# A change to a kernel

A Trainium2 kernel in raw Bass. Each change is traced through the code before it is run; then its result is given, and at the end why.

## The inputs

From the reference program:

~~~python
D_MODEL = 1024
BATCH = 1
SEQ = 1024
DEPTH = 1
D_MIX = D_MODEL
D_CONV = D_MIX // 2
CONV_GROUPS = 8
D_GLA = D_MIX - D_CONV
GLA_HEADS = 4
HEAD_V = D_GLA // GLA_HEADS
HEAD_K = HEAD_V // 2
D_GLA_K = GLA_HEADS * HEAD_K
GATE_RANK = 16
GATE_NORMALIZER = 16.0
CHUNK = 64
D_FF = 2816
CONV_WIDTH = 3
EPS = 1e-6
SPLIT_SIZES = (D_CONV, D_CONV, D_CONV,
               D_GLA_K, D_GLA_K, D_GLA, D_GLA,
               GATE_RANK, GATE_RANK)
D_IN = sum(SPLIT_SIZES)
N_MIXERS = 2
RMS_EPS = 1e-6
MLA_HEADS = 8
QK_NOPE_DIM = 128
QK_ROPE_DIM = 64
V_HEAD_DIM = 128
Q_LORA_RANK = 384
KV_LORA_RANK = 256
ROPE_THETA = 10000.0
Q_BLOCK = 128
MLA_WIDTH = MLA_HEADS * V_HEAD_DIM
MLA_QK_DIM = QK_NOPE_DIM + QK_ROPE_DIM
MLA_IN_WIDTH = Q_LORA_RANK + KV_LORA_RANK + QK_ROPE_DIM + MLA_WIDTH
HYENA_WIDTH = D_MODEL
HYENA_ORDER = 2
SHORT_CONV = 3
POS_EMB_DIM = 33
POS_BANDS = (POS_EMB_DIM - 1) // 2
FILTER_HIDDEN = 64
N_DIRS = 2
DECAY_TARGET = 1e-2
FAST_DECAY_PCT = 0.3
def setup_inputs(seed=0):
    out = dict(first_inputs(seed))
    for name, value in second_inputs(seed + 1).items():
        if name != "x":
            out[name + "_2"] = value
    return out
def setup_inputs(seed=0):
    import zlib
    import numpy as np
    out = dict(_drawn_inputs(seed))
    spreads = {}
    factors = {'gate_bias_fwd': 4.613,
     'gate_bias_bwd': 4.299,
     'l0_norm_2': 8.0,
     'l0_q_norm_2': 8.0,
     'l0_kv_norm_2': 8.0,
     'final_norm_2': 5.9}
    for name, (base, spread) in spreads.items():
        noise = np.random.default_rng([zlib.crc32(name.encode()), seed]).standard_normal(out[name].shape)
        drawn = base * np.exp(spread * noise) if base else spread * noise
        out[name] = jnp.asarray(drawn.astype(out[name].dtype))
    for name, factor in factors.items():
        out[name] = (out[name] * factor).astype(out[name].dtype)
    return out
~~~

## The kernel

This version passes the check below. Parts that the changes do not touch are left out, as marked.

~~~python
from contextlib import ExitStack
import concourse.bass as bass
from concourse import mybir
ACT = mybir.ActivationFunctionType
ALU = mybir.AluOpType
AX = mybir.AxisListType
F32 = mybir.dt.float32
F32R = mybir.dt.float32r
U8 = mybir.dt.uint8
P = 128
T = 1024
HT = 512
D = 1024
KT = D // P
TT = T // P
# ... lines 16 to 20 left out
DMA = 16
EPS = 1e-6
MH = 8
ROPE = 64
# ... lines 25 to 29 left out
STG = 2
U_CONV = 13
U_OUT = 25
U_FF = U_OUT + 16
SP = 5
NS = FT - SP
U_SW = U_FF + 2 * SP
U_DOWN = U_SW + 7 * NS
DK = FT // 2
DOWNS = 7 * DK
U_L0 = U_DOWN + DOWNS
# ... lines 41 to 44 left out
BY_ACT = (1, 2, 3, *range(U_OUT + 2, U_L0 + 4), *range(U_L0 + 5, U_L0 + 14))
# ... lines 46 to 53 left out
SW_TAKEN = [(q + back, part) for q in range(SP, FT + 1) for back, part in ((-1, "C22"), (-1, "C12"), (0, "C11"))
            if SP <= q + back < FT]
SW_TAKEN[0:2] = [(SP, "C22"), (SP, "C11")]
# ... lines 57 to 63 stand in the diff
E_CONV = U_CONV
E_OUT = U_OUT
E_L0 = E_OUT + 2 * KT
# ... lines 67 to 76 left out
def block_kernel(nc, xT, w_units, cols, w_gate, cos_t, sin_t, ident_t, mask_t, outT):
    ctx = ExitStack()
    with ctx:
# ... lines 80 to 83 left out
        def over(*tensors):
            with ExitStack() as s:
                return [s.enter_context(nc.sbuf_tensor(*t)) for t in tensors]
        mix = nc.dram_tensor("mix", (12 * P, T), F32, kind="Internal").ap()
        resid1 = nc.dram_tensor("resid1", (KT, P, T), F32, kind="Internal").ap()
        resid2 = nc.dram_tensor("resid2", (KT, P, T), F32, kind="Internal").ap()
# ... lines 90 to 104 left out
        rstd = sb("rstd", [P, T])
# ... lines 106 to 111 left out
        yo, = over(("yo", [P, KT, T], F32))
# ... lines 113 to 122 left out
        pth, ptl, vh, vl, pp = over(
            ("pth", [P, TT, HT], F32R), ("ptl", [P, TT, HT], F32R), ("vh", [P, TT, 2 * P], F32R),
            ("vl", [P, TT, 2 * P], F32R), ("pp", [P, 4, T], F32))
        y3, res = over(("y3", [P, KT, T], F32), ("res", [P, KT, T], F32))
        sb("region2", [P, 16 * T])
        yah, yal, cum, m01, lr, wg = over(
            ("yah", [P, 4, T], F32R), ("yal", [P, 4, T], F32R), ("cum", [P, HEADS, T], F32),
            ("m01", [P, T], F32), ("lr", [P, T], F32), ("wg", [P, HEADS, P], F32))
        spill, _y, sgo, _z, spv, scf, scb = over(
            ("spill", [P, 3, T], F32), ("pad3", [P, 4, T], F32), ("sgo", [P, T], F32), ("pad4", [P, HEADS, T], F32),
            ("spv", [P, NCH, P], F32), ("scf", [P, HT], F32), ("scb", [P, HT], F32))
        _i, rks, rkw = over(("pad15", [P, 4, T], F32), ("rks", [P, KT, 32], F32), ("rkw", [P, KT, 32], F32))
        _w, xr = over(("pad5", [P, 12, T], F32), ("xr", [P, 2, T], F32))
        uu, t3h, t3l, t4l, t1h, t1l, cc = over(
            ("uu", [P, 2, T], F32), ("t3h", [P, 4, HT], F32R), ("t3l", [P, 4, HT], F32R), ("t4l", [P, 4, HT], F32R),
# ... lines 138 to 146 stand in the diff
        _a, _b, knh, knl, rope, qpb = over(
            ("pad6", [P, 4, T], F32), ("pad7", [P, CT, T], F32), ("knh", [P, 2, T], F32R),
# ... lines 149 to 155 left out
        def bank(n):
            return psum[:, n, :]
        def slot(n):
            return psum[:, 2 * n:2 * n + 2, :].rearrange("p a b -> p (a b)")
        def in_slot(n):
            return wh[:, n], wl[:, n]
        EXTRA = ((wx[:, 0], wx[:, 1]), (wx[:, 2], wx[:, 3]))
# ... lines 163 to 167 left out
        SW_PLACES = {"P1": half_slot(2 * SP - 1, 0), "P2": half_slot(2 * SP - 1, 1),
                     "P6": half_slot(2 * SP, 0), "P5": half_slot(2 * SP, 1),
                     "P7": half_slot(2 * SP + 1, 0), "P4": half_slot(2 * SP + 1, 1), "P3": (sw3[:, 0:4], sw3[:, 4:8])}
        T0, T1 = slice(0, HT), slice(HT, T)
# ... lines 172 to 205 left out
        def product_unit(q, kind):
            return U_SW + SW_UNITS.index((q, kind))
        def product_done(q, kind):
            return U_SW + SW_ORDER.index((q, kind)) + 1
        def taken_after(q, part):
            return 2 * SP + SW_TAKEN.index((q, part)) + 1
        def snapped_after(q, n):
            return 3 * (q - SP) + n + 1
        def snap_place(q, n):
            return (root[:, T0], (root[:, T1], rstd[:, T0])[(q - SP) % 2], rstd[:, T1])[n]
        def made(name, piece):
            return 2 * SW_MADE.index(name) + piece + 1
# ... lines 218 to 223 stand in the diff
        def pair_stage(q, s):
            return wstage[:, (U_SW + s) % STG]
        def pair_staged(q, s):
            n = U_SW + 2 * (q - SP) + s
            return w_loaded[n % STG], DMA * (n // STG + 1)
# ... lines 229 to 232 left out
        def ring(u):
            return (u - U_L0 + 1) % RING
        def place(u):
            if u < U_OUT:
                return in_slot(u % RING)
            if u < U_FF + 5:
                return OUT_PLACES[u - U_OUT]
            if u < U_SW:
                return in_slot((u - U_FF + 2) % RING)
            if u < U_DOWN:
                return SW_PLACES[SW_UNITS[u - U_SW][1]]
# ... lines 244 to 250 stand in the diff
                return None
            if U_OUT + 3 <= u < U_OUT + 7:
                return U_OUT
            if u == U_OUT + 7:
                return U_OUT + 1
            if u in (U_OUT + 8, U_OUT + 9):
                return u - 6
            if u in (U_OUT + 10, U_OUT + 11):
                return U_OUT + 1
            if U_OUT + 12 <= u < U_FF + 5:
                return u - DEEP + 1
            if U_FF + 5 <= u < U_FF + 8:
                return u - 3
            if U_SW <= u < U_DOWN:
# ... lines 265 to 268 left out
            if U_DOWN <= u < U_DOWN + 4:
                return product_done(FT - 1, ("P1", "P6", "P5", "P2")[u - U_DOWN])
# ... lines 271 to 277 stand in the diff
        def dram_unit(u):
            return u if u < U_OUT + KT else u - KT if u < U_SW else u - KT - 5 * NS - (DOWNS - FT)
        def down_unit(p):
            return w_units[U_DOWN - KT - 5 * NS + p]
        def left_dram(s):
# ... lines 283 to 288 stand in the diff
            if k < CT:
                return ch[:, PART[k], :], cl[:, PART[k], :]
# ... lines 291 to 293 left out
        def last_out(m, half):
            return bank(7) if m == half == 0 else slot(m % 3)[:, half * HT:half * HT + HT]
# ... lines 296 to 316 left out
        w_loaded = [sem(f"w_loaded{i}") for i in range(STG)]
        w_high, w_split, w_act = sem("w_high"), sem("w_split"), sem("w_act")
        unit_done = sem("unit_done")
        col_in, const_in, tile_in = sem("col_in"), sem("const_in"), [sem(f"tile_in{k}") for k in range(KT)]
        ones_set, m01_set, pad_set = sem("ones_set"), sem("m01_set"), sem("pad_set")
        mask_set = sem("mask_set")
        h_hi, h_lo, sq_ready, sq_used = sem("h_hi"), sem("h_lo"), sem("sq_ready"), sem("sq_used")
        root_ready, rstd_ready, evac = sem("root_ready"), sem("rstd_ready"), sem("evac")
# ... lines 325 to 339 left out
        half_tile, norm_sum = sem("half_tile"), sem("norm_sum")
        xr_in = [[sem(f"xr_in{k}{half}") for half in range(2)] for k in range(2)]
        res_scaled, res_ready, res_out = sem("res_scaled"), sem("res_ready"), sem("res_out")
        sw_sum, sw_hi, sw_lo, sw_snap = sem("sw_sum"), sem("sw_hi"), sem("sw_lo"), sem("sw_snap")
        w_sum, val_taken, halves_done = sem("w_sum"), sem("val_taken"), sem("halves_done")
        up_evac, tap_sum, act_silu, a_mul = sem("up_evac"), sem("tap_sum"), sem("act_silu"), sem("a_mul")
# ... lines 346 to 351 stand in the diff
        y_even, y_odd = sem("y_even"), sem("y_odd")
        rope_in, rope_part, kp_sum, kp_hi, kp_lo = sem("rope_in"), sem("rope_part"), sem("kp_sum"), sem("kp_hi"), sem("kp_lo")
# ... lines 354 to 359 left out
        s_inv, p_ready, t_done, pt_hi, pt_lo = sem("s_inv"), sem("p_ready"), sem("t_done"), sem("pt_hi"), sem("pt_lo")
# ... lines 361 to 363 left out
        half_done, y_scaled = sem("half_done"), sem("y_scaled")
# ... lines 365 to 370 left out
        def wait(eng, s, v):
            if not isinstance(v, int) or v > 0:
                eng.wait_ge(s, v)
        PIECES = (
# ... lines 375 to 381 left out
        AHEAD = ("K0", "K1", "N0", "R0")
        FIRST = ("R0", "N0", "K0", "K1")
        PAIR = len(PIECES[0]) + len(PIECES[1])
        def order_of(pair, par):
            return OPENING if isinstance(pair, int) and pair == par == 0 else PIECES[par]
        def pieces(pair, par, step, place, last):
            base, found = pair * PAIR + (len(AHEAD) + len(PIECES[0]) * par), []
            order = order_of(pair, par)
            for j, (at, where, kind, bk) in enumerate(order):
                if (at, where) == (step, place) and not (last and par and kind in AHEAD):
                    before = max((k + 1 for k in range(j) if order[k][3] == bk), default=bk - 7)
# ... lines 393 to 400 left out
        def _(sync):
            def load(u, s, reuse):
                if reuse is not None:
                    sync.wait_ge(w_split, reuse)
                sync.dma_start(wstage[:, s], w_units[dram_unit(u)]).then_inc(w_loaded[s], DMA)
            load(1, 1, None)
            for b in range(0, KT, 4):
                sync.dma_start(wstage[:, 0, b:b + 4], w_units[dram_unit(2)][:, b:b + 4]).then_inc(w_loaded[0], DMA)
            for k in range(4, KT):
                sync.dma_start(xin[:, k, :], xT[k]).then_inc(tile_in[k], DMA)
            sync.dma_start(rks[:, :, :], w_units[0][:, :, 0:32]).then_inc(rank_in, DMA)
# ... lines 412 to 414 left out
            def load_unit(u):
                load(u, loads(u) % STG, u - STG + 1)
            def load_pair(q):
                sync.wait_ge(w_split, U_SW if q == SP else product_unit(q - 1, "P4") + 1)
                for s in range(2):
                    n = U_SW + 2 * (q - SP) + s
                    sync.dma_start(pair_stage(q, s), w_units[n - KT]).then_inc(w_loaded[n % STG], DMA)
# ... lines 422 to 453 left out
            for h in range(HEADS):
# ... lines 455 to 460 left out
                load_unit(U_CONV + 3 * h + 4)
                load_unit(U_CONV + 3 * h + 5)
                if h + 1 < HEADS:
                    load_q(h + 1)
                load_unit(U_CONV + 3 * h + 6)
# ... lines 466 to 477 stand in the diff
                else:
                    sync.wait_ge(w_split, U_DOWN + s - 4 + 1)
# ... lines 480 to 493 left out
            def load_right(i):
# ... lines 495 to 497 left out
                if n == 0:
                    sync.wait_ge(unit_done, product_done(FT - 1, "P6") if p < 8 else U_DOWN)
                elif n == 1:
                    sync.wait_ge(unit_done, U_DOWN)
# ... lines 502 to 507 left out
                else:
                    sync.wait_ge(unit_done, product_done(FT - 1, "P5") if p < 8 else product_done(FT - 1, "P2"))
# ... lines 510 to 519 stand in the diff
                load_unit(u)
            for q in range(SP, FT):
                load_pair(q)
                if SUMS <= q < SUMS + DK:
                    load_blocks(q - SUMS)
                if SUMS < q <= SUMS + DK:
                    store_sums(q - SUMS - 1)
            load_right(0)
            load_right(1)
            for s in range(DOWNS):
                load_left(s)
                if s + 2 < DK:
# ... lines 532 to 542 stand in the diff
                for k in ((0, 1, 2, 3, 4, 5, 6, 7), (3, 0, 4, 1, 5, 2, 6, 7))[part]:
                    sync.wait_ge(*finished(part, k))
                    sync.dma_start(outT[k, :, PARTS[part]], y3[:, k, PARTS[part]]).then_inc(out_half, DMA)
# ... lines 546 to 550 left out
        def _(pool):
# ... lines 552 to 561 left out
            def split_one(u):
                high, low = place(u)
                if u not in BY_ACT:
# ... lines 565 to 569 left out
                    pool.wait_ge(w_high, u - (u > U_L0 + 4) - sum(v < u for v in BY_ACT))
                else:
                    pool.wait_ge(w_act, BY_ACT.index(u) + 1)
                pool.tensor_tensor(low, stage(u), high.bitcast(F32), ALU.subtract).then_inc(w_split, 1)
            def key_differences(h):
# ... lines 575 to 579 left out
                for rows, last, signal in ((slice(0, CH), CH - 1, to_first), (slice(CH, P), 0, to_last)):
                    pool.tensor_tensor(ko3[rows], c3[rows, :, last:last + 1].to_broadcast([CH, NCH, CH]),
                                       c3[rows], ALU.subtract).then_inc(signal, 1)
# ... lines 583 to 617 left out
            for h in range(HEADS - 1):
                pool.wait_ge(yb_hi, h + 1)
                pool.tensor_tensor(ybl[:, h, :], cum[:, h, :], ybh[:, h, :].bitcast(F32),
                                   ALU.subtract).then_inc(yb_lo, 1)
            for u in range(U_OUT + 3, U_FF + 4):
# ... lines 623 to 634 stand in the diff
            for u in range(U_L0 + 5, NU):
                split_one(u)
            for part in (1, 2):
                t = PARTS[part]
                pool.wait_ge(rstd_ready, 5 + part)
# ... lines 640 to 643 left out
        def _(pe):
# ... lines 645 to 656 left out
            def first_units():
                for k in range(KT):
                    pe.wait_ge(h_hi, k + 1)
                    for u in (1, 2):
                        if k == 0:
                            pe.wait_ge(w_split, u)
# ... lines 663 to 767 left out
            def gla_norm(h):
                pe.wait_ge(osq_ready, h + 1)
                sums(slot(3), sq[:, 0, :]).then_inc(osum_done, 1)
# ... lines 771 to 783 left out
            for c in range(12):
                for k in range(KT):
# ... lines 786 to 788 left out
                    if k == 0:
                        pe.wait_ge(w_split, U_CONV + c + 1)
# ... lines 791 to 797 left out
            def out_half(half, m, ks):
                t = slice(half * HT, half * HT + HT)
                high, low = place(U_OUT + half * KT + m)
                if ks[0] == 0:
                    pe.wait_ge(w_split, U_OUT + half * KT + m + 1)
# ... lines 803 to 828 left out
            def next_layer(n, base, places, emptied, after, sum_bank):
                pe.wait_ge(*emptied(sum_bank))
# ... lines 831 to 837 stand in the diff
                    for k in range(KT):
                        if n == 1 and j == 0:
# ... lines 840 to 851 left out
                for k in range(KT):
                    pe.wait_ge(h_lo, KT + halves_before(n, 1) + k + 1)
# ... lines 854 to 866 left out
            def ff_unit(j, count):
                pe.wait_ge(w_split, count + (U_FF + 1))
                pe.wait_ge(up_evac, count - 3)
                unit(slot(j % 4), (j + 2) % RING, H)
            def fifth_unit(base, rooted, emptied):
                pe.wait_ge(w_split, base + 5)
# ... lines 873 to 880 left out
            for half in range(2):
                for j in (2 * SP - 2, 2 * SP - 1):
                    if not half:
                        pe.wait_ge(w_split, U_FF + j + 1)
# ... lines 885 to 889 left out
                mm.then_inc(halves_done, 1) if not half else None
            def product(q, kind):
                first, second, third = 4 * (q % 2), 4 * (q % 2) + 1, 4 * (q % 2) + 2
                pe.wait_ge(w_split, product_unit(q, kind) + 1)
# ... lines 894 to 904 left out
                high, low = SW_PLACES[kind]
# ... lines 906 to 927 left out
            def down(s):
                f, p = divmod(s, DK)
                high, low = left_place(s)
# ... lines 931 to 969 left out
            def piece(number, kind, bk, out_before, pair, par):
# ... lines 971 to 974 left out
                if bk == 6 and not (isinstance(pair, int) and pair < 0):
                    wait(pe, og_ready, pair * 4 + (2 * par - (1 if kind == "N1" else 0)))
# ... lines 977 to 992 left out
            for j in range(5, len(L0_SLOTS)):
# ... lines 994 to 998 left out
                pe.wait_ge(w_split, U_L0 + j + 1)
# ... lines 1000 to 1003 left out
                if j in (8, 9):
# ... lines 1005 to 1009 left out
                    sums(slot(3), (c_total, root[:, :])[j - 8]).then_inc(csum_done, 1)
            def scores(pair, par, n):
                c = pair * 16 + (8 * par + n)
                g, q = n // 4, slice(n % 4 * P, n % 4 * P + P)
                wait(pe, s_exp, c - 1)
# ... lines 1015 to 1021 left out
                elif n % 4 == 0:
                    wait(pe, piece_out, pair * PAIR + (len(AHEAD) + len(PIECES[0]) * par + (1 if par else 2) * g))
                    pe.wait_ge(qp_lo, pair * 4 + (2 * g + par + 1))
                for half in range(2):
# ... lines 1026 to 1028 left out
                    for m, (a, b) in enumerate(((qnh, knh[:, par]), (qnh, knl[:, par]), (qnl, knh[:, par]),
                                                ((qps, qpb)[par], kph), ((qps, qpb)[par], kpl))):
                        mm = pe.matmul(slot(n % 2)[:, t], a[:, g, q], b[:, t], start=m == 0, stop=m == 4)
                        if (half, m) == (0, 0) and (n == unit_last(pair, par) or (n == 6 and par == 0)):
                            mm.then_inc(unit_done, 1)
                mm.then_inc(s_done, 1)
            def unit_last(pair, par):
                return 4 if isinstance(pair, int) and pair == par == 0 else 3
# ... lines 1037 to 1048 stand in the diff
                for k in range(TT):
                    for m, (w, x) in enumerate(((vh, pth), (vh, ptl), (vl, pth))):
                        mm = pe.matmul(bank(6), w[:, k, e], x[:, k, :], start=k == 0 and m == 0,
                                       stop=k == TT - 1 and m == 2)
# ... lines 1053 to 1061 left out
            def head_pair(pair, first, last):
                for par in range(2):
                    for n in range(8):
                        scores(pair, par, n)
                        before = (pair, 0) if par else (pair - 1, 1)
# ... lines 1067 to 1078 left out
                        if last and (par, n) in FILL_AT:
                            k = FILL_AT.index((par, n))
                            if k == 0:
                                pe.wait_ge(w_split, U_LAST + 1)
# ... lines 1083 to 1089 left out
            def first_heads(m, ks):
                pe.wait_ge(w_split, U_LAST + m + 1)
# ... lines 1092 to 1110 left out
            for m in range(2, KT - 2):
                pe.wait_ge(w_split, U_LAST + m + 1)
# ... lines 1113 to 1134 left out
            for part in range(3):
                t = PARTS[part]
                for m in (KT - 2, KT - 1):
                    if part == 0:
                        pe.wait_ge(w_split, U_LAST + m + 1)
# ... lines 1140 to 1154 left out
        def _(act):
            act.dma_start(col[:, :], cols).then_inc(col_in, DMA)
            for k in range(4):
                act.dma_start(xin[:, k, :], xT[k]).then_inc(tile_in[k], DMA)
            def high_and_square(src, gain, k, t, used, meanwhile=None):
                act.activation(hh[:, k, t], src, ACT.Copy, scale=col[:, gain + k:gain + k + 1]).then_inc(h_hi, 1)
                if meanwhile is not None:
                    weight_high(meanwhile)
# ... lines 1163 to 1173 stand in the diff
                act.wait_ge(half_sum, count)
                take_root(root[:, half * HT:half * HT + HT], bank(n), D, 0, half_root)
            weight_high(1)
# ... lines 1177 to 1180 left out
            weight_high(3)
            act.wait_ge(norm_sum, 1)
            act.wait_ge(ones_set, 1)
            take_root(root[:, :], slot(0), D, 0, root_ready)
            def gate_logs(g):
# ... lines 1186 to 1189 left out
                else:
                    act.wait_ge(rstd_ready, 1)
# ... lines 1192 to 1230 left out
            def conv_high(j):
                act.wait_ge(conv_sum, j * 3 + 3)
                act.activation(yah[:, j, :], conv[:, :], ACT.Copy).then_inc(ya_hi, 1)
# ... lines 1234 to 1451 left out
            for q in range(SP + 1, FT):
# ... lines 1453 to 1460 left out
                early = q < SP + 3
# ... lines 1462 to 1494 left out
            def phase_done(f, m):
                act.wait_ge(*((down_done, 3 * f + m + 1) if m < 3 else (unit_done, U_DOWN + DK * (f + 1))))
            def taken(f, m):
                to = (m, T1) if f == 0 else (4 + m, T0) if f == 1 else (m, T0) if f == 2 else (4 + m, T1)
                phase_done(f, m)
                act.activation(yo[:, to[0], to[1]], bank(down_bank(f, m)), ACT.Copy).then_inc(y_even, 1)
            def squared(half, m):
# ... lines 1502 to 1510 left out
                act.activation(sq[:, m % 2, t] if m else root[:, t], yo[:, m, t], ACT.Square).then_inc(fsq_ready, 1)
            def residual_moved(k):
                residual_tile(2, 0, k, C_L0)
                act.dma_start(resid2[k, :, T0], yo[:, k, T0]).then_inc(res_out, DMA)
                if k + 2 < KT:
                    act.dma_start(xr[:, k % 2, T0], resid1[k + 2, :, T0]).then_inc(xr_in[k % 2][0], DMA)
            for s in range(7, DOWNS):
# ... lines 1518 to 1522 left out
                if s == 2 * DK:
                    act.wait_ge(res_out, 2 * KT * DMA)
                    for j in range(2):
                        act.wait_ge(act_out[j], FT // 2 * DMA)
                    first_residuals(resid1)
# ... lines 1528 to 1532 left out
                if s == 5 * DK + 5:
                    squared(0, 6)
                    squared(0, 7)
# ... lines 1536 to 1557 stand in the diff
            act.dma_start(sint[:, :], sin_t).then_inc(rope_in, DMA)
            for k in range(KT):
                residual_tile(2, 1, k, C_L0)
            norm_root(2, 1, 0)
            weight_high(U_L0 + 5)
            for n in range(CT):
# ... lines 1564 to 1567 left out
                if n >= 2:
                    weight_high(U_L0 + 4 + n)
# ... lines 1570 to 1576 left out
            act.activation(kph[:, :], yo[:, 1, :], ACT.Copy).then_inc(kp_hi, 1)
# ... lines 1578 to 1580 left out
            for n in range(2):
# ... lines 1582 to 1584 left out
                for k in (range(QT), range(QT, CT))[n]:
                    act.wait_ge(c_norm, k + 1)
                    if k == 0:
                        act.wait_ge(res_out, 4 * KT * DMA)
                    act.activation(ch[:, k, :], c_tile(k), ACT.Copy).then_inc(c_hi, 1)
# ... lines 1590 to 1594 left out
            def piece(number, kind, bk, out_before, pair, par):
                if kind[0] == "R":
                    g = int(kind[1])
                    act.wait_ge(qp_sum, pair * 2 + (3 if kind in AHEAD else 2))
                    for q in (qps, qpb):
                        act.activation(q[:, g, :], rope[:, 0, :], ACT.Copy).then_inc(qp_hi, 1)
# ... lines 1601 to 1609 left out
                act.activation(out, bank(bk), ACT.Copy).then_inc(piece_hi, 1)
# ... lines 1611 to 1643 left out
            def head_pair(pair, first, last):
                for par in range(2):
                    before = (pair, 0) if par else (pair - 1, 1)
# ... lines 1647 to 1724 left out
        def _(dve):
# ... lines 1726 to 1833 left out
            def states(h):
# ... lines 1835 to 1837 left out
                for n in range(NCH - 1):
                    for way, rows, c, to in ((0, slice(0, CH), n, n + 1),
# ... lines 1840 to 1842 left out
                        dve.scalar_tensor_tensor(spv[rows, to, :], spv[rows, c, :],
                                                 dec[rows, h % 2, c:c + 1], chunk_kv(c)[rows, :], ALU.mult,
                                                 ALU.add).then_inc(state_step, 1)
# ... lines 1846 to 1873 left out
            dve.tensor_tensor(ybl[:, HEADS - 1, :], cum[:, HEADS - 1, :], f32(ybh[:, HEADS - 1, :]),
                              ALU.subtract).then_inc(yb_last, 1)
            def add_squares(out, src, m, signal, count):
                if m == 0:
                    dve.tensor_copy(out, src).then_inc(signal, 1)
                else:
                    dve.wait_ge(signal, count)
                    dve.tensor_tensor(out, out, src, ALU.add).then_inc(signal, 1)
            def out_added(half, m):
# ... lines 1883 to 1886 left out
                dve.tensor_tensor(root[:, t], root[:, t], sq[:, m % 2, t], ALU.add).then_inc(acc_step, 1)
            def residual_tile(n, half, k, post, gain):
                t = slice(half * HT, half * HT + HT)
                before = halves_before(n, half)
                low = lambda k: low_of(yo[:, k, t], gain, k, t, KT + before + k + 1)
                if k == 0:
                    dve.wait_ge(half_rstd, 2 * n - 1 + half)
                dve.scalar_tensor_tensor(yo[:, k, t], yo[:, k, t], col[:, post + k:post + k + 1],
                                         rstd[:, t], ALU.mult, ALU.mult).then_inc(res_scaled, 1)
# ... lines 1896 to 1903 stand in the diff
                    dve.tensor_tensor(root[:, t], root[:, t], sq[:, k % 2, t], ALU.add).then_inc(sq_used, 1)
                if k > 1:
                    squares(k - 1)
                if k == KT - 1:
                    low(k)
                    squares(k)
            def norm_inverse(n, half):
                t = slice(half * HT, half * HT + HT)
                dve.wait_ge(root_ready, 2 * n + half)
                dve.reciprocal(rstd[:, t], root[:, t]).then_inc(rstd_ready, 1)
# ... lines 1914 to 1932 left out
            def half_scaled(out, half, signal):
                t = slice(half * HT, half * HT + HT)
                dve.tensor_tensor(out[:, t], bank(half), rstd[:, t], ALU.mult).then_inc(signal, 1)
# ... lines 1936 to 1938 left out
            dve.wait_ge(rstd_ready, 3)
            dve.wait_ge(res_out, 2 * KT * DMA)
            def ff_parts(p):
                return cc[:, 0, :], cc[:, 1 + p % 2, :]
            def projected(p, s):
                dve.wait_ge(unit_done, U_FF + 2 * p + s + 1)
# ... lines 1945 to 1948 left out
            def taps(p, s, nth):
# ... lines 1950 to 1952 left out
                for n in (0, 2):
# ... lines 1954 to 1956 left out
                    dve.scalar_tensor_tensor(part[:, to], uu[:, 1 - s, of], tap(n), part[:, to], ALU.mult,
                                             ALU.add).then_inc(tap_sum, 1)
# ... lines 1959 to 1998 left out
            def block_sums(i):
                low, high = sum_set(i)
# ... lines 2001 to 2007 left out
            def left_low(s):
                high, low = left_place(s)
# ... lines 2010 to 2085 left out
            for q in range(SP + 1, FT):
# ... lines 2087 to 2103 left out
                early = q < SP + 3
# ... lines 2105 to 2127 left out
            def phase_done(f, m):
                dve.wait_ge(*((down_done, 3 * f + m + 1) if m < 3 else (unit_done, U_DOWN + DK * (f + 1))))
            def joined(f, m):
                k, t, before = {3: (m, T0, 8 + m), 4: (4 + m, T0, 4 + m), 5: (m, T1, m)}[f]
                phase_done(f, m)
                dve.wait_ge(y_even, before + 1)
                dve.tensor_tensor(yo[:, k, t], yo[:, k, t], bank(down_bank(f, m)), ALU.add).then_inc(y_odd, 1)
            def added(half, m):
# ... lines 2136 to 2138 left out
                    dve.wait_ge(acc_step, (KT - 1) * (2 + half) + m - 1)
                dve.tensor_tensor(root[:, t], root[:, t], sq[:, m % 2, t], ALU.add).then_inc(acc_step, 1)
# ... lines 2141 to 2146 stand in the diff
                if f == 4 and p in (8, 9, 10):
                    added(0, p - 7)
# ... lines 2149 to 2159 left out
                if s in HALF_AT:
                    residual_tile(2, 0, HALF_AT.index(s), C_FPOST, C_L0)
# ... lines 2162 to 2166 left out
            dve.tensor_copy(yo[:, 5, T1], bank(down_bank(6, 1))).then_inc(y_odd, 1)
            phase_done(6, 3)
            dve.wait_ge(y_even, 13)
# ... lines 2170 to 2179 stand in the diff
            dve.wait_ge(rstd_ready, 5)
            def rotate(src, cosv, sinv, out, tmp, parts, count, signal, mid):
# ... lines 2182 to 2185 left out
                dve.tensor_tensor(out, out, tmp, ALU.add).then_inc(signal, 1)
            dve.wait_ge(unit_done, U_L0 + 1)
            dve.wait_ge(half_tile, 2)
            half_scaled(acc[:, :], 1, evac)
            def key_taken():
                q = ROPE // 2
                dve.wait_ge(res_out, 4 * KT * DMA)
                dve.wait_ge(unit_done, U_L0 + CT)
# ... lines 2194 to 2200 left out
            for n in range(CT):
                if n == CT - 1:
                    key_taken()
                if n:
                    dve.wait_ge(unit_done, U_L0 + (n + 1 if n < CT - 1 else CT + 1))
# ... lines 2206 to 2210 left out
                else:
                    dve.wait_ge(cacc_step, n)
                    dve.tensor_tensor(total, total, sq[:, n % 2, :], ALU.add).then_inc(cacc_step, 1)
            def gate_tile(m):
                dve.wait_ge(unit_done, U_L0 + 7 + m)
# ... lines 2216 to 2226 left out
            dve.tensor_tensor(kpl[:, :], yo[:, 1, :], f32(kph[:, :]), ALU.subtract).then_inc(kp_lo, 1)
            dve.wait_ge(kp_lo, 1)
            for n in range(2):
# ... lines 2230 to 2237 left out
                for k in tiles:
                    dve.wait_ge(c_hi, k + 1)
                    dve.tensor_tensor(cl[:, k, :], c_tile(k), f32(ch[:, k, :]), ALU.subtract).then_inc(c_lo, 1)
# ... lines 2241 to 2244 left out
            def low(dst, src, high_, count, wait, signal):
                dve.wait_ge(wait, count)
                dve.tensor_tensor(dst, src, f32(high_), ALU.subtract).then_inc(signal, 1)
# ... lines 2248 to 2255 left out
            def one_low(q, half, high, highs, lows):
                dve.wait_ge(qp_hi, high)
                for a, b in zip(highs, lows):
                    low = dve.tensor_tensor(q[b:b + 32, half, :], rope[a:a + 32, 0, :], f32(q[a:a + 32, half, :]),
                                            ALU.subtract)
                low.then_inc(qp_lo, 1)
# ... lines 2262 to 2283 left out
            def maxima(pair, par, n):
                c = pair * 16 + (8 * par + n)
                dve.wait_ge(s_done, c + 1)
                dve.reduce_max(stat[:, n % 4, 0:1], slot(n % 2), AX.X).then_inc(s_max, 1)
# ... lines 2288 to 2290 left out
            def inverse_sum(pair, par, n):
                c = pair * 16 + (8 * par + n)
                dve.wait_ge(s_exp, c + 1)
# ... lines 2294 to 2301 stand in the diff
                wait(dve, head_out[g], pair * (2 * DMA) + DMA * par)
                t = slice(g * HT, g * HT + HT)
                dve.tensor_tensor(root[:, t], bank(6), rstd[:, t], ALU.mult).then_inc(og_ready, 1)
            def head_pair(pair, first, last):
                for par in range(2):
                    before = (pair, 0) if par else (pair - 1, 1)
# ... lines 2308 to 2347 left out
            for m in range(KT - 2):
                dve.wait_ge(unit_done, U_LAST + m + 1)
                dve.wait_ge(*residual_in(m))
                if m:
                    dve.tensor_tensor(y3[:, m, :], slot(m % 3), res[:, m, :], ALU.add).then_inc(evac, 1)
                else:
                    dve.tensor_tensor(y3[:, 0, 0:HT], last_out(0, 0), res[:, 0, 0:HT], ALU.add)
                    dve.tensor_tensor(y3[:, 0, HT:T], last_out(0, 1), res[:, 0, HT:T], ALU.add).then_inc(evac, 1)
# ... lines 2356 to 2500 left out
~~~

## The check

Each version is built for the chip and then run in the instruction-level simulator with its race detector on. The run must end, and the outputs must be finite and agree with the reference within bounds. A version can fail by a data race, a semaphore race, a deadlock, NaN or inf, wrong values, a read of memory that it has not written, or a refusal by the build. The simulator fills memory that was never written with NaN and refuses most reads of bytes that still belong to an earlier tile. The race detector takes semaphore waits and drains, with what follows from them, as order. Queue order serves between TensorE's matmuls and transposes, except in the row-tile case below; on another engine it does not order a compute instruction's write after an earlier compute instruction's read, whatever the distance. It also counts as data races, when nothing orders them, two engines on one PSUM bank and 32-partition quadrant, reads included; two matmuls from different row tiles of one tiling mode into one bank and quadrant; and two Pool instructions in which different Q7 cores both read or both write the same 16 partitions, the cores being counted from each operand's start partition. A wait on an engine's compute instruction covers its earlier compute instructions. Most reads of SBUF or PSUM bytes last written under another tensor's name are refused, padding included.

## Change 1, to the kernel above

~~~diff
--- before.py
+++ after.py
@@ -57,7 +57,7 @@
 SW_MADE = ("T1", "T3", "B11", "B21", "T2", "T4", "B22")
 SW_RIGHT = {"P1": "B11", "P2": "B21", "P3": "B22", "P4": "T4", "P5": "T1", "P6": "T2", "P7": "T3"}
 LEFT_AT = ((0, 0), (1, 0), (1, 1), (0, 1))
-SUMS = SP + 3
+SUMS = SP + 5
 HALF_AT = tuple(5 * DK + n for n in (9, 10, 12, 13, 15, 16, 18, 19))
 PART = (3, 4, 0, 1, 2)
 L0_SLOTS = (0, 1, 2, 3, 0, 1, 2, 3, 0, 1, 2, 3, 0, 1)
@@ -138,9 +138,10 @@
             ("t1h", [P, 4, HT], F32R), ("t1l", [P, 4, HT], F32R), ("cc", [P, 3, T], F32))
         _g, t3f, t4f, _h, t1f = over(("pad13", [P, 4, T], F32), ("t3f", [P, 4, HT], F32), ("t4f", [P, 4, HT], F32),
                                      ("pad14", [P, 2, T], F32), ("t1f", [P, 4, HT], F32))
+        early, = over(("early", [P, 2, 8, P], F32R))
         _j, late = over(("pad16", [P, 8, T], F32), ("late", [P, 8, HT], F32))
         _x, wx = over(("pad8", [P, 8, T], F32), ("wx", [P, 4, 8, P], F32R))
-        kw, = over(("kw", [P, KT, ROPE], F32))
+        _k, kw = over(("pad17", [P, 4, T], F32), ("kw", [P, KT, ROPE], F32))
         kph, kpl, cost, sint, cl, cq, acc = over(
             ("kph", [P, T], F32R), ("kpl", [P, T], F32R), ("cost", [P, T], F32), ("sint", [P, T], F32),
             ("cl", [P, CT, T], F32R), ("cq", [P, CT, T], F32), ("acc", [P, T], F32))
@@ -218,6 +219,8 @@
         def loads(u):
             return u if u < U_SW else u - 5 * NS - DOWNS
         def stage(u):
+            if u == U_L0:
+                return t4f[:, 2:4, :].rearrange("p a (b c) -> p (a b) c", c=P)
             return wstage[:, loads(u) % STG]
         def staged(u):
             return w_loaded[loads(u) % STG], DMA * (loads(u) // STG + 1)
@@ -244,7 +247,7 @@
             if u < U_L0:
                 return left_place(u - U_DOWN)
             if u < U_L0 + 4:
-                return (EXTRA[0], EXTRA[1], in_slot(2), in_slot(1))[u - U_L0]
+                return ((early[:, 0], early[:, 1]), EXTRA[1], in_slot(2), in_slot(1))[u - U_L0]
             return in_slot(ring(u))
         def place_free(u):
             if u <= RING:
@@ -271,7 +274,7 @@
             if U_DOWN <= u < U_L0:
                 return u - 3
             if U_L0 <= u < U_L0 + 4:
-                return (U_DOWN + 6 * DK, U_DOWN + 6 * DK, U_DOWN, U_L0 - 2)[u - U_L0]
+                return (None, U_DOWN + 6 * DK, U_DOWN, U_L0 - 2)[u - U_L0]
             if u in (U_L0 + 5, U_L0 + 6, U_L0 + 7):
                 return U_L0 + (0, 4, 3)[u - U_L0 - 5]
             return u - RING + 1
@@ -283,6 +286,10 @@
             f, p = divmod(s, DK)
             part, upper = ((0, 0), (1, 1), (0, 0), (0, 1), (1, 0), (0, 1), (1, 1))[f]
             return (down_unit if f in (0, 5, 6) else down_sums.__getitem__)(DK * upper + p)[:, 4 * part:4 * part + 4]
+        def residual_place(half, k):
+            return xr[:, k % 2, T1 if half and k // 2 % 2 == 0 else T0]
+        def residual_loaded(n, half, k):
+            return xr_in[k % 2][half], DMA * (4 * (n - 1) + k // 2 + 1)
         def halves_before(n, half):
             return 2 * KT * (n - 1) + KT * half
         def head_parts(k):
@@ -346,6 +353,7 @@
         act_out = [sem(f"act_out{j}") for j in range(2)]
         a_hi, a_lo, down_done = sem("a_hi"), sem("a_lo"), sem("down_done")
         sums_made = sem("sums_made")
+        early_high, early_low = pad_set, halves_done
         left_in, sums_in, sums_out = (q_in, k_in, v_in, const_in), spilled[0], spilled[1]
         def left_loaded(s):
             return left_in[s % 4], DMA * ((2 * HEADS, 2 * HEADS, HEADS, 3)[s % 4] + s // 4 + 1)
@@ -466,12 +474,16 @@
                 if h + 1 < HEADS:
                     load_v(h + 1)
             load_unit(U_OUT + 4)
-            def move_residual(n, half, k, source, dest):
-                t = slice(half * HT, half * HT + HT)
-                sync.wait_ge(res_ready, halves_before(n, half) + k + 1)
-                sync.dma_start(dest[k, :, t], yo[:, k, t]).then_inc(res_out, DMA)
-                if k + 2 < KT:
-                    sync.dma_start(xr[:, k % 2, t], source[k + 2, :, t]).then_inc(xr_in[k % 2][half], DMA)
+            def more_residuals(n, source):
+                sync.wait_ge(res_ready, halves_before(n, 1))
+                for k in (2, 3):
+                    sync.dma_start(residual_place(1, k), source[k, :, T1]).then_inc(xr_in[k % 2][1], DMA)
+            def move_residual(n, k, source, dest):
+                sync.wait_ge(res_ready, halves_before(n, 1) + k + 1)
+                sync.dma_start(dest[k, :, T1], yo[:, k, T1]).then_inc(res_out, DMA)
+                if k + 4 < KT:
+                    sync.wait_ge(*residual_loaded(n, 1, k + 2))
+                    sync.dma_start(residual_place(1, k + 4), source[k + 4, :, T1]).then_inc(xr_in[k % 2][1], DMA)
             def load_left(s):
                 if s < 4:
                     sync.wait_ge(w_split, product_unit(FT - 1, "P4") + 1)
@@ -510,10 +522,12 @@
                 source, half = ((p, 1), (p, 0), (DK + p, 0), (DK + p, 1))[n]
                 sync.dma_start((right_x, right_z, right_w, right_y)[n][p], acts[source, :, half * HT:half * HT + HT])\
                     .then_inc(tile_in[i % DEEP], DMA)
-            for u in range(U_OUT + 5, U_FF + 6):
+            for u in range(U_OUT + 5, U_FF + 5):
                 load_unit(u)
+            more_residuals(1, xT)
+            load_unit(U_FF + 5)
             for k in range(KT):
-                move_residual(1, 1, k, xT, resid1)
+                move_residual(1, k, xT, resid1)
                 if k == 3:
                     load_unit(U_FF + 6)
             for u in range(U_FF + 7, U_SW):
@@ -532,11 +546,18 @@
                     load_right(s + 2)
                 if 5 <= s < 5 + 3 * DK:
                     load_right(DK + s - 5)
-            load(U_L0, loads(U_L0) % STG, U_L0 - 2)
-            for u in range(U_L0 + 1, U_L0 + 7):
+                if s == 4 * DK + 9:
+                    sync.wait_ge(sw_sum, KT + 4 + 4 * DK)
+                    sync.dma_start(stage(U_L0), w_units[dram_unit(U_L0)]).then_inc(w_loaded[loads(U_L0) % STG], DMA)
+            load_unit(U_L0 + 1)
+            load(U_L0 + 2, loads(U_L0 + 2) % STG, U_L0)
+            more_residuals(2, resid1)
+            for u in range(U_L0 + 3, U_L0 + 6):
                 load_unit(u)
             for k in range(KT):
-                move_residual(2, 1, k, resid1, resid2)
+                move_residual(2, k, resid1, resid2)
+                if k == 1:
+                    load_unit(U_L0 + 6)
             for u in range(U_L0 + 7, NU):
                 load_unit(u)
             for part in range(2):
@@ -623,12 +644,12 @@
                 split_one(u)
             pool.wait_ge(half_root, 2)
             split_one(U_FF + 4)
-            pool.wait_ge(w_split, U_L0)
-            for u in range(U_L0, U_L0 + 4):
+            pool.wait_ge(w_split, U_L0 + 2)
+            for u in range(U_L0 + 2, U_L0 + 4):
                 split_one(u)
             pool.wait_ge(half_root, 4)
             pool.wait_ge(*staged(U_L0 + 4))
-            pool.wait_ge(unit_done, U_DOWN)
+            pool.wait_ge(unit_done, U_L0)
             pool.tensor_tensor(kw[:, :, :], stage(U_L0 + 4)[:, :, 0:ROPE],
                                col[:, C_L0:C_L0 + KT].unsqueeze(2).to_broadcast([P, KT, ROPE]), ALU.mult).then_inc(w_split, 1)
             pool.wait_ge(h_lo, 5 * KT)
@@ -831,7 +852,7 @@
                 if n == 2:
                     norm_sum_half(n, 0, sum_bank)
                 for j in range(4):
-                    pe.wait_ge(w_split, base + j + 1)
+                    pe.wait_ge(*((early_low, 2) if n == 2 and j == 0 else (w_split, base + j + 1)))
                     pe.wait_ge(*emptied(2 * j))
                     if n == 2 and j == 3:
                         pe.wait_ge(root_ready, 2 * n)
@@ -1037,12 +1058,14 @@
             def turn(pair, par, n):
                 c = pair * 16 + (8 * par + n)
                 pe.wait_ge(p_ready, c + 1)
-                wait(pe, pt_lo, c)
+                before = pair * 32 + 2 * (8 * par + n)
                 for k in range(TT):
+                    if k in (0, TT // 2):
+                        wait(pe, pt_lo, before - (k == 0))
                     mm = pe.transpose(slot(2)[:, k * P:(k + 1) * P], pp[:, n % 4, k * P:(k + 1) * P], idn[:, :])
                 mm.then_inc(t_done, 1)
             def weigh(pair, par, g, out_before):
-                pe.wait_ge(pt_lo, pair * 16 + (8 * par + 4 * g + 4))
+                pe.wait_ge(pt_lo, pair * 32 + 2 * (8 * par + 4 * g + 4))
                 pe.wait_ge(piece_out, out_before)
                 wait(pe, og_ready, pair * 4 + (2 * par + g))
                 e = slice(par * P, par * P + P)
@@ -1163,11 +1186,11 @@
                 if k >= 3:
                     act.wait_ge(sq_used, used + k - 2)
                 act.activation(sq[:, k % 2, t] if k else root[:, t], src, ACT.Square).then_inc(sq_ready, 1)
-            def weight_high(u):
+            def weight_high(u, signal=None, by=1):
                 act.wait_ge(*staged(u))
                 if place_free(u) is not None:
                     act.wait_ge(unit_done, place_free(u))
-                act.activation(place(u)[0], stage(u), ACT.Copy).then_inc(w_act, 1)
+                act.activation(place(u)[0], stage(u), ACT.Copy).then_inc(signal or w_act, by)
             def take_root(out, src, count, eps, signal):
                 act.activation(out, src, ACT.Sqrt, bias=epsc[:, eps:eps + 1], scale=1.0 / count).then_inc(signal, 1)
             def half_roots(half, n, count):
@@ -1536,22 +1559,23 @@
                     taken(4, 3)
                 if s == 5 * DK + 7:
                     half_roots(0, KT - 1, 3)
+                if s == 5 * DK:
+                    weight_high(U_L0, early_high)
                 for k in range(KT):
                     if s == min(HALF_AT[k] + 1, HALF_AT[-1]):
                         residual_moved(k)
             for m in range(4):
                 squared(1, m)
-            for j in range(2):
-                weight_high(U_L0 + j)
             taken(6, 0)
             squared(1, 4)
             taken(6, 2)
             squared(1, 5)
+            weight_high(U_L0 + 1, w_act, 2)
             squared(1, 6)
             squared(1, 7)
-            weight_high(U_L0 + 2)
             norm_root(2, 0, 6)
             half_roots(1, 7, 4)
+            weight_high(U_L0 + 2)
             weight_high(U_L0 + 3)
             act.wait_ge(unit_done, U_L0)
             act.dma_start(cost[:, :], cos_t).then_inc(rope_in, DMA)
@@ -1896,8 +1920,8 @@
                 if k:
                     low(k - 1)
                 dve.wait_ge(res_scaled, before + k + 1)
-                dve.wait_ge(xr_in[k % 2][half], DMA * (4 * (n - 1) + k // 2 + 1))
-                dve.tensor_tensor(yo[:, k, t], yo[:, k, t], xr[:, k % 2, t], ALU.add).then_inc(res_ready, 1)
+                dve.wait_ge(*residual_loaded(n, half, k))
+                dve.tensor_tensor(yo[:, k, t], yo[:, k, t], residual_place(half, k), ALU.add).then_inc(res_ready, 1)
                 def squares(k):
                     dve.wait_ge(sq_ready, KT + before + k + 1)
                     dve.wait_ge(sq_used, (KT - 1) * (2 * n - 1 + half) + k - 1)
@@ -2141,6 +2165,9 @@
             for s in range(7, DOWNS):
                 a_low(s)
                 f, p = divmod(s, DK)
+                if s == 5 * DK + 1:
+                    dve.wait_ge(early_high, 2)
+                    dve.tensor_tensor(place(U_L0)[1], stage(U_L0), f32(place(U_L0)[0]), ALU.subtract).then_inc(early_low, 1)
                 if f == 4 and p in (4, 5):
                     for m in ((0, 1), (2, 3))[p - 4]:
                         joined(3, m)
@@ -2170,10 +2197,13 @@
             dve.tensor_tensor(yo[:, 7, T1], yo[:, 7, T1], bank(down_bank(6, 3)), ALU.add).then_inc(y_odd, 1)
             for m in range(4, KT):
                 added(1, m)
-            norm_inverse(2, 0)
+            dve.wait_ge(w_act, BY_ACT.index(U_L0 + 1) + 1)
+            dve.tensor_tensor(place(U_L0 + 1)[1], stage(U_L0 + 1), f32(place(U_L0 + 1)[0]), ALU.subtract).then_inc(w_split, 2)
             half_inverse(1, 4)
             for k in range(KT):
                 residual_tile(2, 1, k, C_FPOST, C_L0)
+            norm_inverse(2, 0)
+            dve.wait_ge(rstd_ready, 4)
             dve.wait_ge(half_done, 2)
             half_scaled(acc[:, :], 0, half_tile)
             norm_inverse(2, 1)
@@ -2294,8 +2324,10 @@
                 dve.reciprocal(stat[:, n % 4, 3:4], stat[:, n % 4, 2:3]).then_inc(s_inv, 1)
             def turned(pair, par, n):
                 q = slice(n % 4 * P, n % 4 * P + P)
-                low(ptl[:, :, q], slot(2).rearrange("p (k q) -> p k q", k=TT), pth[:, :, q],
-                    pair * 16 + (8 * par + n + 1), pt_hi, pt_lo)
+                for half in range(2):
+                    k = slice(TT // 2 * half, TT // 2 * half + TT // 2)
+                    low(ptl[:, k, q], bank(4 + half).rearrange("p (k q) -> p k q", k=TT // 2), pth[:, k, q],
+                        pair * 16 + (8 * par + n + 1), pt_hi, pt_lo)
             def gated(pair, par, g):
                 dve.wait_ge(pv_done, pair * 4 + (2 * par + g + 1))
                 dve.wait_ge(gate_in[g], pair * (2 * DMA) + DMA * (par + 1))
~~~

### Trace

**Step 1. Hunks in diff order.**
- `SUMS` goes from SP+3 to SP+5.
- A new overlay `early` is 2·8·128 words, and `kw` moves to 4T.
- `stage(U_L0)` becomes `t4f[:, 2:4]`. `place(U_L0)` becomes `early`, and its `place_free` entry becomes None.
- `residual_place` and `residual_loaded` are new and use `xr` and `xr_in`.
- `early_high` and `early_low` alias `pad_set` and `halves_done`.
- Sync gets `more_residuals`, a new `move_residual`, an early load at s = 4·DK+9, and reordered loads.
- Pool skips U_L0 and U_L0+1. `kw` now waits `unit_done` U_L0.
- PE waits `early_low` for j = 0. `turn` and `weigh` count `pt_lo` in halves.
- Act takes U_L0's high at s = 5·DK, and U_L0+1's with an increment of 2.
- DVE makes both lows, moves `norm_inverse(2, 0)`, and splits `turned` by bank.

**Step 2. SUMS.** FT is 22 and DK is 11. Blocks run for q = 10..20, and `store_sums` for q = 11..21. The loop's last q is 21, so i = 10 is still stored. It fits exactly. DVE's use of the constant is left out.

**Step 3. Overlays.** From the pads, uu is 0..2T, t3h 2T..4T, t3l 4T..6T, t4l 6T..8T, t1h 8T..10T and t1l 10T..12T. `early` covers 0..2T. The stage is `t4f[:, 2:4]`, or 7T..8T. Its rearrange gives [P, 8, 128], the shape of the weight tile. `kw` is 4T..4.5T. Later kph and kpl take 0..2T, cost and sint 2T..4T, and cl starts at 4T. Cost is loaded after `act.wait_ge(unit_done, U_L0)` and does not touch `early`. The local `early = q < SP + 3` in the Act and DVE functions does not rebind the name that `place` closes over. Who reads 7T..8T last is hidden behind `sw_sum, KT + 4 + 4 * DK`.

**Step 4. U_L0 handshake.** Act waits `staged(U_L0)`, writes `early[:, 0]`, and increments pad_set. DVE waits 2, writes the low, and increments halves_done. PE waits 2. PE's single earlier increment of halves_done is printed. The earlier pad_set increment is not. Act signals at s = 5·DK and DVE waits at 5·DK+1, so the direction is sound.

**Step 5. Counts of w_act and w_split.** U_L0 no longer increments w_act. U_L0+1 adds 2, giving index(U_L0)+2 = index(U_L0+1)+1, which is what DVE waits. DVE adds 2 to w_split, from U_L0 to U_L0+2, which Pool waits. PE at j = 1 waits U_L0+2. These agree. Whether an engine increment of 2 is refused is not settled by a printed line. The Trainium skill (SKILL overview) speaks of compute increments of 1, but the page does not show a build refusal.

**Step 6. Loads on Sync.** U_L0+1 waits w_split U_L0, and U_L0+2 also waits U_L0. U_L0+2 shares w_loaded with U_L0. Can both be in flight? DVE's early low waits Act, which waited `staged(U_L0)`. Later left lows on DVE lead to w_split U_L0, so U_L0's load is complete. U_L0+3 waits U_L0+2, which DVE supplies. `load_unit(U_L0 + 6)` waits U_L0+5, made by the kw product. That product needs half_root 4, unit_done U_L0 and its load, none of which needs tile 2 onward. No cycle appears.

**Step 7. DVE and Act order at the tail.** Act's `weight_high(U_L0 + 1)` needs `unit_done` U_DOWN+6·DK, and follows `taken(6, 2)` and `squared(1, 5)`. DVE's low comes after `added(1, 7)`, for which Act's `squared(1, 7)` is issued without needing that low. Act's U_L0+3 needs the load behind w_split U_L0+2, already given by DVE before its residual tiles. `norm_inverse(2, 0)` makes rstd_ready 4, and DVE waits 4 before `half_scaled`. No deadlock is seen.

**Step 8. Attention.** For tile c, `turned` now adds 2 to pt_lo. `turn` waits 2c−1 before k = 0 and 2c before k = 4. For c = 1 these are 1 and 2. Value 1 means that DVE has read bank 4, and Act's read was over through pt_hi. Value 2 frees bank 5. For c = 0, −1 is skipped. `weigh` at g = 0 waits 8, four tiles of two. Banks 4 and 5 are separate, so no collision arises here.

**Step 9. Residual places.** For half 1, k = 0, 1 use T1, k = 2, 3 use T0, k = 4, 5 use T1, and k = 6, 7 use T0. Is T0 free when `more_residuals` writes it? It waits `res_ready, halves_before(n, 1)`: 8 for n = 1 and 24 for n = 2. All half 0 adds have then read T0. The k = 4 load waits for tile 0's add, and the k = 6 load for tile 2's add. The data places hold.

**Step 10. Residual semaphores.** `residual_loaded(1, 1, 0)` is (xr_in[0][1], 16), and k = 2 is (xr_in[0][1], 32). The first load of k = 0 is issued by Act in `first_residuals`, whose body is left out. Formerly Sync issued k = 2's load after `res_ready ≥ halves_before + 1`, and that add followed DVE's wait on k = 0's load. Now `more_residuals` issues k = 2 after res_ready 8 only. The eighth add is half 0, k = 7, and it waited `xr_in[1][0]`. Half 0 adds never wait `xr_in[...][1]`.

Does anything else show k = 0 of half 1 complete? Act's issue of it is not completion. The printed Sync lines before `more_residuals` wait only w_split. DVE's first wait on `xr_in[0][1]` comes at half 1, after the eighth add. Nothing printed orders the two loads.

So two DMAs may both be raising xr_in[0][1] when DVE waits 16. The skill's DMA page warns that two DMAs in flight on one semaphore can fill each other's count, so the value may be met by k = 2's increments. The same holds for xr_in[1][1] with k = 1 and 3, and again at n = 2 with value 80 against 96.

**Step 11. The other loads on those semaphores.** `move_residual` at k = 0 waits `residual_loaded(n, 1, 2)` before it issues k = 4. This closes the 2 against 4 overlap, and k = 2 does the same for 4 against 6. Only the first pair lacks such a wait.

**Step 12. Weighing.** The strongest finding is the unordered pair of loads on `xr_in[k][1]`, first at n = 1: DVE's wait for 16 can be met by increments of either DMA. It depends on no data values. A hidden wait tied to half 1's first loads would close it, but no printed line does. Hidden overlay users at 0..2T and 7T..8T remain a lesser doubt. The forecast is a semaphore race.

Verdict before the run: it fails with a semaphore race (chance of passing: 30 in 100).

### Result

The version passed the check. It also gave the right result on a Trainium2 chip.

## Why change 1 passed

A near version failed with a data race:

~~~text
RaceCondition: Single-core race (core 0)
READ(rstd) without proper synchronization with prior op WRITE(rstd) which is DVE instruction #1053, but this READ is only synchronized with DVE instructions through #1050.
Prior Instruction I-14758 : DVE Reciprocal wait:S[root_ready]>=4 out=[dt.float32@rstd_set:[[1024, 128], [1, 512]]] in=[dt.float32@root_set:[[1024, 128], [1, 512]]]  update:S[rstd_ready]++1
Current Instruction I-14760 : DVE TensorTensor wait:S[half_done]>=2 out=[dt.float32@acc_set:[[1024, 128], [1, 512]]] in=[dt.float32@psum_set:[[4096, 128], [1, 512]], dt.float32@rstd_set:[[1024, 128], [1, 512]]] op=AluOpType.mult  update:S[half_tile]++1
~~~

From that version to this one:

~~~diff
--- before.py
+++ after.py
@@ -2204,4 +2204,5 @@
                 residual_tile(2, 1, k, C_FPOST, C_L0)
             norm_inverse(2, 0)
+            dve.wait_ge(rstd_ready, 4)
             dve.wait_ge(half_done, 2)
             half_scaled(acc[:, :], 0, half_tile)
~~~

The result is a pass, and the clearest break point is the moved `norm_inverse(2, 0)`. It now stands after the eight `residual_tile(2, 1, ...)` calls, directly before `half_scaled(acc[:, :], 0, half_tile)`. Its reciprocal writes `rstd[:, T0]`, and `half_scaled` reads the same 512 columns.

In the kernel before the change, the reciprocal came first. Later DVE waits, such as `dve.wait_ge(res_scaled, before + k + 1)`, covered it, because a wait on an engine's compute instruction covers its earlier compute instructions.

The near version lacked `dve.wait_ge(rstd_ready, 4)`. Only `half_done >= 2` stood between the two. The message names the pair: Reciprocal I-14758 is DVE #1053, and TensorTensor I-14760 was synchronized only through #1050. The added wait is on the reciprocal's own signal. Its value fits: `dve.wait_ge(rstd_ready, 3)` stands before the FF part, this reciprocal makes 4, and `norm_inverse(2, 1)` makes the later 5.

The deciding rule comes from the message: a DVE read after a DVE write of the same columns needs a wait or an explicit drain. The VectorE page agrees, since its DRAIN does not make that read safe. Harm from the near version on a chip was not run.

What orders the first two loads on each `xr_in[k][1]` is not printed. The simulator pass settles nothing there for the chip; the chip run gave the right result.

The trace in hindsight. Step 10 produced the wrong forecast. It said "Nothing printed orders the two loads" and turned that into a race, though it had noted that the body of `first_residuals` is left out. The counts are right: 16 against 32 at n = 1, and 80 against 96 at n = 2. The DMA page's warning about one semaphore for two loads in flight is also real. What was assumed is that nothing left out orders the loads. The passing version was not reported for it, and the printed code cannot show whether they overlap in flight.

Step 7 visited the decisive place in one sentence, "DVE waits 4 before `half_scaled`", but only as a deadlock check. It never asked which wait protected `rstd[:, T0]` once the reciprocal no longer preceded the residual tiles. The printed `norm_inverse`, `half_scaled` and the wait between them show both the hazard and its closure. Step 12 then ranked an unproved hazard above the evidence of the closed ones.

To carry over. When a Vector write is moved next to its Vector reader, check that a wait that covers the write, such as one on its own signal, or an explicit drain stands between them, since the waits of the instructions once in between no longer cover it. An ordering that depends on left-out lines should be kept as a doubt and not counted as a fault.
